# A change to a kernel

A Trainium2 kernel in raw Bass for eight cores. Each change is traced through the code before it is run; then its result is given, and at the end why.

## The inputs

From the reference program:

~~~python
D_MODEL = 1024
BATCH = 8
SEQ = 2048
DEPTH = 2
DEC_BATCH = 128
DEC_SEQ = 1
PAST_LEN = 16384
PAGE_SIZE = 128
N_MIXERS = 2
N_CONV_LAYERS = (DEPTH + 1) // 2
N_GMLP_LAYERS = DEPTH // 2
CONV_WIDTH = 31
CONV_CTX = CONV_WIDTH - 1
GMLP_CHUNK = 128
GMLP_WIDTH = 2 * D_MODEL
GMLP_GROUPS = 8
GMLP_GROUP_DIM = GMLP_WIDTH // GMLP_GROUPS
D_FF = -(-8 * D_MODEL // (3 * 256)) * 256
EPS = 1e-6
kernel_name = "hybrid_conformer_conv_chunk_gmlp_adaln_step"
def setup_inputs(seed: int = 0) -> dict:
    key = jax.random.key(seed)
    ks = iter(jax.random.split(key, 40))
    f32 = jnp.float32
    nrm = lambda shape, s: jax.random.normal(next(ks), shape, f32) * s
    gain = lambda shape: 1.0 + nrm(shape, 0.02)
    D, E, F, C, G = D_MODEL, GMLP_WIDTH, D_FF, GMLP_CHUNK, GMLP_GROUPS
    NA, NB = N_CONV_LAYERS, N_GMLP_LAYERS
    return {
        "x_prompt": nrm((BATCH, SEQ, D), 1.0),
        "x_sample": nrm((DEC_BATCH, DEC_SEQ, D), 1.0),
        "c_prompt": nrm((BATCH, D), 1.0),
        "c_sample": nrm((DEC_BATCH, D), 1.0),
        "state_conv": nrm((NA, DEC_BATCH, CONV_CTX, D), 0.5),
        "w_ada": nrm((DEPTH, D, 6 * D), 0.5 * D ** -0.5),
        "b_ada": nrm((DEPTH, 6 * D), 0.02),
        "norm_mix_g": gain((DEPTH, D)),
        "norm_ffn_g": gain((DEPTH, D)),
        "final_norm_g": gain((D,)),
        "conv_w_pw1": nrm((NA, D, 2 * D), D ** -0.5),
        "conv_b_pw1": nrm((NA, 2 * D), 0.02),
        "conv_w_dw": nrm((NA, CONV_WIDTH, D), CONV_WIDTH ** -0.5),
        "conv_b_dw": nrm((NA, D), 0.02),
        "conv_ln_g": gain((NA, D)),
        "conv_ln_b": nrm((NA, D), 0.02),
        "conv_w_pw2": nrm((NA, D, D), D ** -0.5),
        "conv_b_pw2": nrm((NA, D), 0.02),
        "gmlp_w_in": nrm((NB, D, 2 * E), D ** -0.5),
        "gmlp_b_in": nrm((NB, 2 * E), 0.02),
        "gmlp_ln_g": gain((NB, E)),
        "gmlp_ln_b": nrm((NB, E), 0.02),
        "gmlp_w_s": nrm((NB, G, C, C), C ** -0.5),
        "gmlp_b_s": gain((NB, G, C)),
        "gmlp_w_out": nrm((NB, E, D), E ** -0.5),
        "gmlp_b_out": nrm((NB, D), 0.02),
        "ffn_w_gate": nrm((DEPTH, D, F), D ** -0.5),
        "ffn_w_up": nrm((DEPTH, D, F), D ** -0.5),
        "ffn_w_down": nrm((DEPTH, F, D), F ** -0.5),
    }
~~~

## The kernel

This version passes the check below. Parts that the changes do not touch are left out, as marked.

~~~python
import contextlib
import numpy as np
import concourse.bass as bass
import concourse.mybir as mybir
from concourse.bass_utils import run_bass_kernel_spmd
F32 = mybir.dt.float32
BF16 = mybir.dt.bfloat16
I32 = mybir.dt.int32
AF = mybir.ActivationFunctionType
ALU = mybir.AluOpType
AX = mybir.AxisListType
NCORES = 8
D = 1024
KC = 8
SEQ = 2048
NT = 512
NTI = 4
NS = 16
E = 2048
EC = 16
FF = 2816
FCH = 22
CW = 31
CTX = 30
EPS = 1e-6
SLOT = 4096
NSLOT = 6
UNIT_CHUNKS = (4, 4, 4, 2, 4, 4)
NU = len(UNIT_CHUNKS)
PP_LAYOUT = [('nmg0', 8), ('nmg1', 8), ('nfg0', 8), ('nfg1', 8), ('fng', 8), ('bada0', 48), ('bada1', 48),
# ... lines 31 to 33 left out
PP_OFF = {}
# ... lines 35 to 38 left out
NPP = _o
NX = NS
SUBS = ((0, 0, 248, NX), (0, 248, 264, 0), (1, 0, NT, 0), (2, 0, NT, 0), (3, 0, NT, 0))
NSUB = len(SUBS)
LASTSUB = (1, 2, 3, 4)
def width(sub):
    return SUBS[sub][2] + SUBS[sub][3]
class Count:
    def __init__(self, known):
        self.sem = None
        self.n = 0
        self.known = known
        self.seen = {}
    def did(self, *key):
        self.n += 1
        self.seen[key] = self.n
        return self.sem, 1
    def landed(self, *key):
        self.n += 16
        self.seen[key] = self.n
        return self.sem, 16
    def mark(self, *key):
        self.seen[key] = self.n
    def at(self, *key):
        assert not self.known or key in self.known, key
        return self.sem, self.known.get(key, 1)
    def all(self):
        return self.sem, max(self.known.values(), default=1)
class Lane:
    def __init__(self, engine):
        self.engine = engine
        self.past = {}
    def wait_ge(self, sem, value):
        if self.past.get(sem.name, 0) < value:
            self.past[sem.name] = value
            self.engine.wait_ge(sem, value)
NORMS = {}
for _t in range(NTI):
    NORMS['c', _t] = dict(l=0, half=1, dst=8 * (_t % 2), rs=78.25, tm=(80.25, 82.25), chunks=False)
    NORMS['f', _t] = dict(l=0, half=2, dst=(16, 0, 8, 24.25)[_t], rs=(24.5, 74.5, 74.5, 74.5)[_t],
                          tm=((26.5, 30.5), (76.5, 80.5), (76.5, 82.5), (76.5, 82.5))[_t], chunks=False)
    NORMS['g', _t] = dict(l=1, half=1, dst=33.5 if _t % 2 == 0 else 0, rs=71.5, tm=(73.5,), chunks=True)
    NORMS['h', _t] = dict(l=1, half=2, dst=(8, 33.5, 16.25, 24.25)[_t], rs=71.5, tm=(73.5,), chunks=False)
def weight_plan():
    def unit(l, u):
        return [('g', l, u), ('u', l, u), ('d', l, u)]
# ... lines 85 to 102 left out
class Background:
    def __init__(self):
        self.q = []
    def add(self, tag, gen):
        self.q.append((tag, gen))
    def step(self, n=1):
        for _ in range(n):
            while self.q:
                if next(self.q[0][1], self) is self:
                    self.q.pop(0)
                    continue
                break
    def finish(self, tag):
        while any(t == tag for t, _ in self.q):
            for _ in self.q[0][1]:
                pass
            self.q.pop(0)
def stages():
    out = []
    emit = out.append
    bank_n = [0, 0]
    kept = set()
    bg = Background()
    def bank():
        while True:
            b = bank_n[0] % 8
            bank_n[0] += 1
            if b not in kept:
                return b
    plan = weight_plan()
    slots = [(k, None) for k in range(NSLOT)]
    where = {}
    def pump(n=99):
        while plan and slots and n:
            n -= 1
            k, old = slots.pop(0)
            key = plan.pop(0)
            where[key] = k
            emit(('load', key, k, old))
    def free(key):
        emit(('free', key))
        slots.append((where[key], key))
        pump()
    def steps(g, n):
        for _ in range(n):
            next(g, None)
    def norm(nid):
        lag = len(NORMS[nid]['tm'])
        for a in (0, 4):
            emit(('nsq', nid, a))
            yield
        yield
        if nid in (('g', 1), ('h', 1), ('h', 2), ('h', 3)):
            yield
            yield
        emit(('nsum', nid, bank()))
        yield
        emit(('nrs', nid))
        yield
        for c in range(KC):
            if c >= lag:
                emit(('nfin', nid, c - lag))
            emit(('nst', nid, c))
            yield
        for c in range(KC - lag, KC):
            emit(('nfin', nid, c))
    def final(t):
        for a in (0, 4):
            emit(('fsq', t, a))
            yield
        yield
        emit(('fsum', t, bank()))
        yield
        emit(('frs', t))
        yield
        for c in range(KC):
            emit(('fout', t, c))
            if c % 2 == 1:
                yield
    def sample_norm(nid):
        emit(('snsq', nid))
        yield
        yield
        emit(('sn', nid, bank()))
        yield
    def ada(l, j, h, b=None):
        emit(('ada', l, j, h, bank() if b is None else b))
        free(('ada', l, j, h))
        emit(('adat', l, j, h))
    def ffn_tile(l, u, sub, hid, place, tick):
        n = UNIT_CHUNKS[u]
        for hc in range(n):
            emit(('gu', l, u, sub, hc, bank(), bank(), hid, place))
            tick()
            if (l, u, sub, hc) == (1, NU - 1, NSUB - 1, 1):
                bg.step(1)
        if u == NU - 1 and sub == NSUB - 1:
            free(('g', l, u))
            free(('u', l, u))
            if l == 1:
                bg.finish(('fin', NTI - 2))
                emit(('lstart',))
                for h, m0 in ((0, 0), (0, 4), (1, 0)):
                    emit(('ldn', h, m0, [bank() for _ in range(4)], hid))
                emit(('lsum', 0, bank()))
                emit(('lrs', 0))
                emit(('ldn', 1, 4, [bank() for _ in range(4)], hid))
                emit(('lout', 0))
                emit(('lsum', 1, bank()))
# ... lines 212 to 214 left out
        for m0 in (0, 4):
            banks = [bank() for _ in range(4)]
            emit(('dn', l, u, sub, m0, banks, hid))
            for mi in range(4):
                emit(('dnx', l, u, sub, m0 + mi, banks[mi], hid))
                if mi % 2 == 1:
                    tick()
    def ffn_phase(l, before=None, halves=(), last=None, done=()):
        it = 0
        for u in range(NU):
            if before is not None:
                before(u)
            lastu = u == NU - 1
            for sub in range(NSUB):
                t = SUBS[sub][0]
                if u == 0 and sub not in done:
                    bg.finish(('f' if l == 0 else 'h', t))
                if lastu and sub > 1 and last is not None:
                    last(t - 1)
                if u > 0 or sub not in done:
                    ffn_tile(l, u, sub, it % 2, 1, lambda: bg.step(1 if sub < 2 else 2))
                it += 1
                if t in (1, 2) and 2 * u + t - 1 < len(halves):
                    ada(*halves[2 * u + t - 1])
            for k in ('d',) if lastu else ('g', 'u', 'd'):
                free((k, l, u))
        if last is not None and l == 0:
            last(NTI - 1)
    def z_tile(t):
        for j in range(KC):
            emit(('z', t, j, bank(), bank()))
            yield
    un = [0]
    def taps(p):
        emit(('u', p, un[0] % 4))
        un[0] += 1
# ... lines 251 to 269 left out
        def silu(c):
            emit(('silu', h, c))
            if c == 3:
                emit(('back', h, 0))
# ... lines 274 to 280 left out
    def finish_half(h):
        emit(('back', h, 1))
        emit(('again', h))
    def e_tile(t):
        for m in range(KC):
            emit(('e', t, m, bank()))
            yield
# ... lines 288 to 320 left out
    for _ in n0:
# ... lines 322 to 334 left out
    for j, (n, m) in enumerate(((2, 0), (1, 0), (2, 1), (2, 1), (2, 1), (2, 1), (2, 1), (1, 1))):
# ... lines 336 to 340 left out
        if j in (5, 7):
            ada(*halves.pop(0))
    bg.finish(('c', 2))
    steps(c0, 2)
    bg.add(('c', 3), norm(('c', 3)))
# ... lines 346 to 352 left out
    steps(sg, 9)
    bg.finish(('c', 3))
    for _ in c0:
        pass
# ... lines 357 to 366 left out
    for _ in ln0:
# ... lines 368 to 390 left out
    for _ in c1:
        pass
    for _ in f0:
# ... lines 394 to 399 left out
    def tick():
        steps(f1, 1)
        if ticks[0] in (3, 5, 7, 8, 9, 11, 12, 13, 14):
            steps(ln1, 1)
        ticks[0] += 1
    ffn_tile(0, 0, 0, 0, 0, tick)
    ffn_tile(0, 0, 1, 1, 0, tick)
    for _ in ln1:
        pass
    finish_half(1)
    emit(('cssc',))
    ffn_tile(0, 0, 2, 0, 0, lambda: None)
    f2, f3 = norm(('f', 2)), norm(('f', 3))
    e2 = e_tile(2)
    steps(e2, 5)
    steps(f2, 1)
    for _ in e2:
        pass
    steps(f2, 1)
    e3 = e_tile(3)
    for n in (0, 3, 3, 3, 3, 0, 0, 0):
        steps(e3, 1)
        steps(f2, n)
    bg.add(('f', 2), f2)
    steps(f3, 2)
    bg.add(('f', 3), f3)
    for h in range(2):
        free(('pw2', h))
    def before(u):
        if 1 <= u <= 3:
            emit(('gset', u - 1, bank(), bank()) if u == 3 else ('gset', u - 1))
    def last0(t):
        if t in (0, 1):
            bg.add(('g', t), norm(('g', t)))
    ffn_phase(0, before, [(1, j, h) for j in range(5) for h in (0, 1)], last0, (0, 1, 2))
    bg.finish(('g', 0))
    def bank4():
        g = bank_n[1] % 2
        bank_n[1] += 1
        return 4 * g
    def v_tile(t):
        for q in range(4):
            emit(('v', t, q, bank4()))
            if t == 1 and q in (1, 2):
                ada(1, 5, q - 1, (bank_n[1] % 2) * 4 + 3)
    sbank = 7
    def u_tile(t):
        n = [0]
        if t == 0:
            kept.add(sbank)
        for c in range(EC):
            first = [cc for cc in range(c, min(c + (4 if t == 0 and c == 0 else 2), c // 4 * 4 + 4))]
            if c % 4 == 0:
                ub = {}
            for cc in first:
                if cc not in ub:
                    ub[cc] = bank()
                    emit(('ug', t, cc, ub[cc]))
            if t == 0 and c == 0:
                emit(('sv', sbank))
            emit(('um', t, c, ub[c], bank(), n[0] % 2))
            n[0] += 1
            if t == 0 and c == 2:
                sb = bank(), bank()
                emit(('svp', *sb))
            if t == 0 and c == 5:
                emit(('svn', *sb))
            if t == 0 and c == 13:
                emit(('svm',))
# ... lines 469 to 476 left out
    def o_tile(t):
        ob = [bank(), bank()]
        if t == NTI - 1:
            for m in range(2):
                emit(('oa', t, m, ob[m]))
        for m in range(KC):
            emit(('o', t, m, ob[m] if m < 2 else bank()))
            if t == 0 and m % 2 == 1:
                emit(('so', m // 2, bank()))
            if m % 2 == 1:
                free(('wo', t, m // 2))
            bg.step(2 if t < NTI - 1 else 1)
    for _ in sample_norm('g'):
        pass
    v_tile(0)
    for t in range(NTI):
        if t == 3:
            bg.finish(('h', 0))
            bg.add(('h', 1), norm(('h', 1)))
        u_tile(t)
        if t + 1 < NTI:
            bg.finish(('g', t + 1))
            v_tile(t + 1)
            if t + 2 == NTI:
# ... lines 501 to 507 left out
        else:
            bg.finish(('h', 1))
            bg.add(('h', 2), norm(('h', 2)))
        o_tile(t)
    bg.add(('h', 3), norm(('h', 3)))
    def last1(t):
        if t == 1:
            emit(('sfsq',))
            emit(('sfin', bank()))
        bg.add(('fin', t), final(t))
    ffn_phase(1, last=last1)
    return out
def build_program():
    first = lay_program(None)[1]
    return lay_program(first)[0]
def lay_program(known):
    nc = bass.Bass("TRN2", target_bir_lowering=False)
    def din(name, shape):
        return nc.dram_tensor(name, list(shape), F32, kind="ExternalInput").ap()
    def dout(name, shape):
        return nc.dram_tensor(name, list(shape), F32, kind="ExternalOutput").ap()
    def scratch(name, shape):
        return nc.dram_tensor(name, list(shape), BF16, kind="Internal").ap()
    xp_d = din("xp", [NTI, 128, KC, NT])
    xs_d = din("xs", [128, KC, NS])
    cin_d = din("cin", [128, KC, 1 + NS])
# ... lines 534 to 557 left out
    ZD = [scratch("scr_z%d" % t, [128, 4, KC, 136]) for t in range(NTI)]
    BD = [scratch("scr_b%d" % k, [128, 4, 1024]) for k in range(4)]
    SCR = {(n, h): scratch("scr_%s%d" % (n, h), [128, 4096]) for n in ('wu', 'wo') for h in range(4)}
    def sb(name, shape, dt=F32):
        return nc.alloc_sbuf_tensor(name, list(shape), dt)
    X = sb("X", [128, KC, SEQ])
    XS = sb("XS", [128, KC, NS])[:, :, :]
    PP = sb("PP", [128, NPP])
    ONES = sb("ONESB", [128, 128], BF16)[:, :]
    CS = sb("CS", [128, KC, 1 + NS], BF16)[:, :, :]
    MOD = sb("MOD0", [128, 6, KC, 1 + NS])
    DER = sb("DER0", [128, 3, KC, 1 + NS])
    ZS = sb("ZS", [128, KC, NS])[:, :, :]
    VF = sb("VFs", [128, EC, NS])[:, :, :]
    ST2 = sb("ST2", [128, 3 * NS])
    HB1 = sb("HB1", [128, 8])
    ZL = sb("ZL", [128, KC, 32])
    WORK = (nc.sbuf_base + 31) // 32 * 32
    WEND = nc.sbuf_usable_end // 32 * 32
    TEMP = WEND - WORK - NSLOT * SLOT * 2
    PS = nc.alloc_psum_tensor("PS", [128, 8, 512], F32)
    made = {}
    def at(name, kb, shape, dt=F32):
        lo = int(kb * 1024)
        size = int(np.prod(shape[1:])) * (4 if dt == F32 else 2)
        assert lo % 32 == 0 and lo + size <= TEMP, (name, kb)
        if (name, lo) not in made:
            v = nc.alloc_sbuf_tensor_at("%s_%d" % (name, len(made)), list(shape), dt, offset=WORK + lo)
            made[name, lo] = v[tuple(slice(None) for _ in shape)]
        return made[name, lo]
    WNAME = {'ada': 'Wada', 'pw1': 'Wpw1', 'pw2': 'Wpw2', 'g': 'Wg', 'u': 'Wu', 'd': 'Wd', 'wv': 'Wv', 'wu': 'Wgu',
# ... lines 589 to 602 left out
    ORDER = stages()
    W = {}
    SLOT_OF = {}
    for st in ORDER:
# ... lines 607 to 612 left out
    def ppc(name, c):
        o, w = PP_OFF[name]
        return PP[:, o + c:o + c + 1]
    def ppv(name):
        o, w = PP_OFF[name]
        return PP[:, o:o + w]
    def xc(t, c):
        return X[:, c, t * NT:(t + 1) * NT]
    def x3(t, a=0, b=KC):
        return X[:, a:b, t * NT:(t + 1) * NT]
    def modcol(j, c):
        return MOD[:, j, c, 0:1]
    def mods(j):
        return MOD[:, j, :, 1:1 + NS]
    def dercol(j, c):
        return DER[:, j, c, 0:1]
    def ders(j):
        return DER[:, j, :, 1:1 + NS]
    o_w = PP_OFF['wdw'][0]
    WDW = PP[:, o_w:o_w + 248].rearrange("p (c k) -> p c k", c=KC)
    CIN = at("CIN", 62.5, [128, KC, 1 + NS])
    SG = at("SG", 16, [128, NT])
    ZT = at("ZT", 20, [128, 4, KC, 136], BF16)
    ZR = [at("ZR", kb, [128, 2, 4, KC, 136], BF16) for kb in (28.5, 45.5)]
    U = [at("U", 62.5 + 2.25 * i, [128, 9, 32, 4], BF16) for i in range(4)]
    YB = [at("YB", 71.5 + 2 * i, [128, NT], BF16) for i in range(2)]
    YQ = [at("YQ", 72.5 + 2 * i, [128, NT], BF16) for i in range(2)]
    WK = at("WK", 75.5, [128, 32, 9, 4], BF16)
    DE = at("DE", 77.75, [128, 32, 4], BF16)
    OQ = at("OQ", 78, [128, 128], BF16)
    CTXF = at("CTXF", 45.5, [128, KC, NS, CTX])
    SA = at("SA", 18, [128, 2 * KC, NS])
    YS = at("YS", 19, [128, KC, NS])
    HBS = at("HBS", 19.5, [128, KC, NS], BF16)
    BBS = at("BBS", 19.75, [128, KC, NS], BF16)
    BBR = [at("BBR", kb, [128, 4, KC, 256], BF16) for kb in (28.5, 45.5)]
    BBC = [[at("BBC", kb + 8 * k, [128, 4, 4, 256], BF16) for k in range(2)] for kb in (0, 28.5)]
    LN = [[at("LN", kb, [128, 256]) for kb in kbs] for kbs in ((78.25, 79.25, 80.25), (82.5, 83.5, 78.5))]
    TT = [at("TT", 78.5 + 2 * i, [128, NT]) for i in range(2)]
    TTS = at("TTS", 82.5, [128, KC, NS])
    HID = [[at("HID", kb, [128, 4, NT], BF16) for kb in kbs] for kbs in ((62.5, 66.5), (41.5, 45.5))]
    SGT = [[at("SGT", kb, [128, NT]) for kb in kbs] for kbs in ((70.5, 72.5), (49.5, 51.5))]
    SGS = [at("SGS", kb, [128, KC, NS]) for kb in (61.5, 32.5)]
    R = at("R", 57.5, [128, EC, 128])
    ROW = R[0:2, :, :].rearrange("p c t -> p (c t)")
    WT = at("WT", 65.5, [128, 8, 128], BF16)
    BVHL = at("BVHL", 67.5, [128, E], BF16)
    TRILB = at("TRILB", 75.5, [128, 128], BF16)
    VS = [at("V", kb, [128, E]) for kb in (8, 49.5)]
    VNB = at("VNB", 16.25, [128, 4, E], BF16)
    UMS = at("UMS", 32.5, [128, EC, NS], BF16)
    VBS = at("VBS", 84.25, [128, EC, NS], BF16)
    STT = [at("ST", 33.25 + 0.125 * i, [128, 32]) for i in range(2)]
    UM = at("UM", 41.5, [128, EC, NT], BF16)
    UF = [at("Uf", 75.5 + 2 * i, [128, NT]) for i in range(2)]
    MX = [at("MX", 79.5 + 2 * i, [128, NT]) for i in range(2)]
    FRS = at("fRS", 53.5, [128, NT])
    FSQ = at("fSQ", 57.5, [128, KC, NT], BF16)
    FRH = at("fRH", 53.5, [128, 2, NT // 2])
    FSH = at("fSH", 57.5, [128, 2, KC, NT // 2], BF16)
    def norm_out(nid):
        if nid in (('f', 0), ('h', 0)):
            return hf0(nid[0])[:, :, NX:NX + NT]
        return at("H" + nid[0], NORMS[nid]['dst'], [128, KC, NT], BF16)
    def hf0(half):
        return at("H" + half, NORMS[half, 0]['dst'], [128, KC, NX + NT], BF16)
    def norm_rs(nid):
        return at("RS" + nid[0], NORMS[nid]['rs'], [128, NT])
    def norm_tm(nid, c):
        tm = NORMS[nid]['tm']
        return at("TM" + nid[0], tm[c % len(tm)], [128, NT])
    SNORM = {'c': (HBS, ST2[:, 0:NS], SA[:, 0:KC, :], 0, 0),
             'f': (hf0('f')[:, :, 0:NS], ST2[:, 0:NS], at("T3S", 83, [128, KC, NS]), 2, 3),
             'g': (at("HS", 32.25, [128, KC, NS], BF16), norm_rs(('g', 0))[:, 0:NS],
                   norm_tm(('g', 0), 0)[:, 0:KC * NS].rearrange("p (c n) -> p c n", c=KC), 0, 0),
             'h': (hf0('h')[:, :, 0:NS], norm_rs(('g', 0))[:, 0:NS],
                   norm_tm(('g', 0), 0)[:, 0:KC * NS].rearrange("p (c n) -> p c n", c=KC), 2, 3)}
    HS = SNORM['g'][0]
    def vbuf(t, q):
        return VS[q % 2 if t == 0 else 0]
    def hf(l, sub):
        t, c0, n, ns = SUBS[sub]
        half = 'f' if l == 0 else 'h'
        if t:
            return norm_out((half, t))
        return hf0(half)[:, :, NX + c0 - ns:NX + c0 + n]
    names = ['pe_done', 'act_done', 'dve_done', 'pool_done']
    names += ['slot%d' % k for k in range(NSLOT)]
    names += ['cin', 'pp', 'xs', 'wk', 'de', 'oq', 'ctx', 'zs', 'csp', 'cssc', 'wst', 'tril', 'bv', 'row', 'bs', 'gv', 'ys']
    names += ['x%d' % i for i in range(5)]
    for i in range(8):
        names += ['zout%d' % i, 'zin%d' % i, 'xagain%d' % i, 'keep%d' % i]
    for i in range(4):
        names += ['bout%d' % i, 'bin%d' % i]
    names += ['y%d' % i for i in range(20)]
    C = {n: Count((known or {}).get(n, {})) for n in names}
    PE, ACT, DVE, POOL = C['pe_done'], C['act_done'], C['dve_done'], C['pool_done']
    SLOTS = [C['slot%d' % k] for k in range(NSLOT)]
    def weights(key):
        return SLOTS[SLOT_OF[key]].at(key)
    def x_there(nid, c):
        l, t = nid
        if l == 'c':
            return C['x%d' % (c // 4)].at() if t == 0 else C['x%d' % (t + 1)].at()
        if l == 'f':
            return DVE.at('e', t, c)
        if l == 'g':
            return DVE.at('dnx', 0, NU - 1, LASTSUB[t], c)
        return DVE.at('o', t, c)
    def tensor(pe):
        empty = {}
        def fill(b, who):
            for w in empty.get(b, ()):
                pe.wait_ge(*w)
            empty[b] = who
        def group(out, pairs, start=True, stop=True):
            n = len(pairs)
            for i, (a, m) in enumerate(pairs):
                ins = pe.engine.matmul(out, lhsT=a, rhs=m, start=(start and i == 0), stop=(stop and i == n - 1))
            return ins
        for st in ORDER:
            k = st[0]
            if k == 'free':
                PE.mark('free', st[1])
            elif k == 'ada':
                _, l, j, h, b = st
                key = ('ada', l, j, h)
                fill(b, [DVE.at('mod', l, j, h)])
                pe.wait_ge(*ACT.at('cs'))
                pe.wait_ge(*weights(key))
                for m in range(4):
                    ins = group(PS[:, b, m * (1 + NS):(m + 1) * (1 + NS)],
                                [(W[key][:, kc, m * 128:(m + 1) * 128], CS[:, kc, :]) for kc in range(KC)])
                ins.then_inc(*PE.did('ada', l, j, h))
            elif k == 'nsum':
                _, nid, b = st
                H = norm_out(nid)
                fill(b, [ACT.at('nln', nid)])
                pe.wait_ge(*DVE.at('ones'))
                pe.wait_ge(*ACT.at('nsq', nid, 4))
                group(PS[:, b, :], [(ONES, H[:, c, :]) for c in range(KC)]).then_inc(*PE.did('nsum', nid))
            elif k == 'sn':
                _, s, b = st
                fill(b, [ACT.at('snln', s)])
                pe.wait_ge(*ACT.at('snsq', s))
                group(PS[:, b, 0:NS], [(ONES, SNORM[s][0][:, c, :]) for c in range(KC)]).then_inc(*PE.did('sn', s))
            elif k == 'z':
                _, t, j, bg, bv = st
                H = norm_out(('c', t))
                w = W['pw1', j // 2]
                pe.wait_ge(*weights(('pw1', j // 2)))
                fill(bg, [ACT.at('z', t, j)])
                pe.wait_ge(*ACT.at('nfin', ('c', t), KC - 1))
                o = 256 + j % 2 * 128
                group(PS[:, bg, :], [(w[:, kc, o:o + 128], H[:, kc, :]) for kc in range(KC)]).then_inc(*PE.did('zg', t, j))
                o = j % 2 * 128
                fill(bv, [DVE.at('z', t, j)])
                group(PS[:, bv, :], [(w[:, kc, o:o + 128], H[:, kc, :]) for kc in range(KC)]).then_inc(*PE.did('z', t, j))
            elif k == 'dw':
                _, h, p, b = st
                c, bb = p // 2, p % 2
                fill(b, [ACT.at('dw', h, p)])
                pe.wait_ge(*DVE.at('u', h, 2 * p + 1))
                for t in (2 * h, 2 * h + 1):
                    pe.wait_ge(*C['zin%d' % (2 * t + c // 4)].at())
                for i in range(2):
                    u = U[(2 * p + i) % 4]
                    ins = group(PS[:, b, 256 * i:256 * i + 256],
                                [(u[:, d].rearrange("p i q -> p (i q)"), ZR[h][:, :, 2 * bb + i, c, 8 - d:136 - d])
                                 for d in range(9)])
                ins.then_inc(*PE.did('dw', h, p))
            elif k == 'st':
                _, h, p = st
# ... lines 786 to 804 left out
            elif k == 'sz':
                b = st[1]
                fill(b, [DVE.at('sz')])
                pe.wait_ge(*DVE.at('sn', 'c'))
                for m in range(2 * KC):
                    w, o = W['pw1', m % 8 // 2], m // 8 * 256 + m % 2 * 128
# ... lines 811 to 813 left out
            elif k in ('sln', 'svp'):
# ... lines 815 to 818 left out
                pe.wait_ge(*DVE.at(k, 'yb'))
                group(PS[:, b1, 0:NS], [(ONES, yb[:, c, :]) for c in range(n)])
                fill(b2, [DVE.at(k, 'sums')])
                pe.wait_ge(*ACT.at(k, 'yq'))
                group(PS[:, b2, 0:NS], [(ONES, yq[:, c, :]) for c in range(n)]).then_inc(*PE.did(k))
            elif k == 'se':
                b = st[1]
# ... lines 826 to 833 left out
            elif k == 'gu':
                _, l, u, sub, hc, b1, b2, hid, place = st
                H, n = hf(l, sub), width(sub)
                wg, wu = W['g', l, u], W['u', l, u]
# ... lines 838 to 840 left out
                fill(b1, [ACT.at('sg', l, u, sub, hc)])
                pe.wait_ge(*ACT.at('nfin', (half, SUBS[sub][0]), KC - 1))
                if SUBS[sub][3]:
                    pe.wait_ge(*DVE.at('sn', half))
                group(PS[:, b1, 0:n], [(wg[:, kc, cols], H[:, kc, :]) for kc in range(KC)]).then_inc(*PE.did('g', l, u, sub, hc))
                pe.wait_ge(*weights(('u', l, u)))
                fill(b2, [DVE.at('hid', l, u, sub, hc)])
                group(PS[:, b2, 0:n], [(wu[:, kc, cols], H[:, kc, :]) for kc in range(KC)]).then_inc(*PE.did('u', l, u, sub, hc))
            elif k == 'dn':
                _, l, u, sub, m0, banks, hid = st
                n, w = UNIT_CHUNKS[u], width(sub)
                wd, hd = W['d', l, u], HID[0 if (l, u) == (0, 0) and sub < 3 else 1][hid]
                pe.wait_ge(*weights(('d', l, u)))
                for mi in range(4):
                    m = m0 + mi
                    fill(banks[mi], [DVE.at('dnx', l, u, sub, m)])
                    pe.wait_ge(*DVE.at('hid', l, u, sub, n - 2))
                    group(PS[:, banks[mi], 0:w], [(wd[:, hc, m * 128:(m + 1) * 128], hd[:, hc, 0:w]) for hc in range(n - 1)],
                          stop=False)
            elif k == 'dnx':
                _, l, u, sub, m, b, hid = st
                n, w = UNIT_CHUNKS[u], width(sub)
                wd, hd = W['d', l, u], HID[0 if (l, u) == (0, 0) and sub < 3 else 1][hid]
                pe.wait_ge(*DVE.at('hid', l, u, sub, n - 1))
                group(PS[:, b, 0:w], [(wd[:, n - 1, m * 128:(m + 1) * 128], hd[:, n - 1, 0:w])],
                      start=False).then_inc(*PE.did('dnx', l, u, sub, m))
# ... lines 867 to 874 left out
            elif k == 'v':
                _, t, q, b0 = st
                H = norm_out(('g', t))
                pe.wait_ge(*ACT.at('nfin', ('g', t), KC - 1))
                pe.wait_ge(*DVE.at('bv'))
                if (t, q) == (0, 0):
# ... lines 881 to 898 left out
            elif k == 'sv':
                b = st[1]
                pe.wait_ge(*DVE.at('sn', 'g'))
                fill(b, [DVE.at('sv'), DVE.at('sum')])
                for c in range(EC):
# ... lines 904 to 906 left out
            elif k == 'ug':
                _, t, c, b = st
                H = norm_out(('g', t))
# ... lines 910 to 956 left out
            elif k == 'fsum':
                _, t, b = st
                fill(b, [ACT.at('fln', t)])
                pe.wait_ge(*ACT.at('fsq', t, 4))
                group(PS[:, b, :], [(ONES, FSQ[:, c, :]) for c in range(KC)]).then_inc(*PE.did('fsum', t))
            elif k == 'sfin':
                b = st[1]
                fill(b, [ACT.at('sfln')])
                pe.wait_ge(*ACT.at('sfsq'))
                group(PS[:, b, 0:NS], [(ONES, FSQ[:, c, 0:NS]) for c in range(KC)]).then_inc(*PE.did('sfin'))
            elif k == 'ldn':
                _, h, m0, banks, hid = st
# ... lines 969 to 971 left out
                for mi in range(4):
                    m = m0 + mi
                    fill(banks[mi], [DVE.at('ldn', h, m)])
                    pe.wait_ge(*DVE.at('hid', 1, NU - 1, NSUB - 1, n - 1))
                    group(PS[:, banks[mi], 0:256], [(W['d', 1, NU - 1][:, hc, m * 128:(m + 1) * 128], HID[1][hid][:, hc, cols])
                                                    for hc in range(n)]).then_inc(*PE.did('ldn', h, m))
            elif k == 'lsum':
                _, h, b = st
                fill(b, [ACT.at('lln', h)])
                pe.wait_ge(*ACT.at('lsq', h, 4))
                group(PS[:, b, 0:256], [(ONES, FSH[:, h, c, :]) for c in range(KC)]).then_inc(*PE.did('lsum', h))
    def scalar(act):
        a = act.engine
        def root(rs, ps, key, scale):
            a.activation(out=rs, in_=ps, func=AF.Ln, bias=EPS, scale=scale).then_inc(*ACT.did(*key))
            act.wait_ge(*ACT.at(*key))
            return a.activation(out=rs, in_=rs, func=AF.Exp, scale=-0.5)
        for st in ORDER:
# ... lines 990 to 993 left out
            elif k == 'nsq':
# ... lines 995 to 1010 left out
                H = norm_out(nid)
                a.activation(out=H[:, c:c + 4, :], in_=x3(nid[1], c, c + 4), func=AF.Square).then_inc(*ACT.did('nsq', nid, c))
            elif k == 'nrs':
                nid = st[1]
                act.wait_ge(*PE.at('nsum', nid))
                if nid[1] > 0 and nid[0] != 'f':
                    act.wait_ge(*DVE.at('nst', (nid[0], nid[1] - 1), KC - 1))
                elif nid[0] == 'g':
                    act.wait_ge(*DVE.at('hid', 0, 0, 2, 3))
                elif nid[0] == 'h':
                    act.wait_ge(*DVE.at('sn', 'h'))
                elif nid == ('f', 1):
                    act.wait_ge(*PE.at('st', 1, 15))
# ... lines 1024 to 1026 left out
            elif k == 'nfin':
# ... lines 1028 to 1035 left out
                a.activation(out=ho, in_=hi, func=AF.Identity,
                             bias=modcol(0 if n['half'] == 1 else 3, c)).then_inc(*ACT.did('nfin', nid, c))
            elif k == 'snsq':
                s = st[1]
# ... lines 1040 to 1054 left out
            elif k == 'sn':
                _, s, b = st
                act.wait_ge(*PE.at('sn', s))
                if s == 'f':
                    act.wait_ge(*DVE.at('sln'))
# ... lines 1060 to 1083 left out
            elif k == 'ln':
                h = st[1]
                mean, rs, msq = LN[h]
                act.wait_ge(*DVE.at('lnv', h))
                a.activation(out=rs, in_=msq, func=AF.Ln, bias=EPS, scale=1.0).then_inc(*ACT.did('lnln', h))
                act.wait_ge(*ACT.at('lnln', h))
                a.activation(out=rs, in_=rs, func=AF.Exp, scale=-0.5).then_inc(*ACT.did('ln', h))
            elif k == 'silu':
                _, h, c = st
# ... lines 1093 to 1099 left out
            elif k == 'e':
# ... lines 1101 to 1106 left out
                else:
                    act.wait_ge(*DVE.at('lnc', 1, KC - 1))
                    act.wait_ge(*ACT.at('nfin', ('f', 1), KC - 1))
                act.wait_ge(*DVE.at('der', 0, 1))
                a.activation(out=TT[m % 2], in_=PS[:, b, :], func=AF.Identity, bias=dercol(1, m),
# ... lines 1112 to 1120 left out
            elif k == 'sln':
                act.wait_ge(*DVE.at('sln', 'sums'))
                root(ST2[:, NS:2 * NS], ST2[:, 2 * NS:3 * NS], ('sln', 'ln'), 1.0).then_inc(*ACT.did('sln', 'rs'))
                act.wait_ge(*DVE.at('sln'))
                act.wait_ge(*PE.at('sln'))
                a.activation(out=BBS, in_=YS, func=AF.Silu).then_inc(*ACT.did('sln', 'silu'))
            elif k == 'gu':
# ... lines 1128 to 1130 left out
                if hc > 1:
                    act.wait_ge(*DVE.at('hid', l, u, sub, hc - 2))
                elif (l, u, sub) == (0, 0, 0):
                    act.wait_ge(*PE.at('st', 1, 15))
# ... lines 1135 to 1139 left out
                else:
                    pu, ps = (u, sub - 1) if sub else (u - 1, NSUB - 1)
                    act.wait_ge(*DVE.at('hid', l, pu, ps, UNIT_CHUNKS[pu] - 2 + hc))
                a.activation(out=SGT[place][hc % 2][:, 0:n], in_=PS[:, b1, 0:n], func=AF.Silu).then_inc(*ACT.did('sg', l, u, sub, hc))
            elif k == 'v':
                _, t, q, b0 = st
                for hf_ in range(2):
# ... lines 1147 to 1151 left out
                    elif q:
                        act.wait_ge(*DVE.at('hid', 0, NU - 1, NSUB - 1, UNIT_CHUNKS[-1] - 1))
                    else:
                        act.wait_ge(*PE.at('u', 0, NU - 1, 3, UNIT_CHUNKS[-1] - 1))
# ... lines 1156 to 1164 left out
            elif k == 'svn':
                act.wait_ge(*DVE.at('svn', 'sums'))
                root(ST2[:, 2 * NS:3 * NS], ST2[:, NS:2 * NS], ('svn', 'ln'), 1.0).then_inc(*ACT.did('svn', 'rs'))
            elif k == 'um':
                _, t, c, b1, b, i = st
# ... lines 1170 to 1217 left out
    def vector(dve):
        v = dve.engine
        def tt(out, in0, in1, op):
            return v.tensor_tensor(out=out, in0=in0, in1=in1, op=op)
        def ts(out, in0, s1, op0, s2=None, op1=None):
            if s2 is None:
                return v.tensor_scalar(out=out, in0=in0, scalar1=s1, scalar2=None, op0=op0)
            return v.tensor_scalar(out=out, in0=in0, scalar1=s1, scalar2=s2, op0=op0, op1=op1)
        def stt(out, in0, s, in1, op0, op1):
            return v.scalar_tensor_tensor(out=out, in0=in0, scalar=s, in1=in1, op0=op0, op1=op1)
        def step(ins, *key):
            ins.then_inc(*DVE.did(*key))
            dve.wait_ge(*DVE.at(*key))
        def wide(ap, n):
            return ap.unsqueeze(2).broadcast_to([128, n, NS])
        def deep(ap, n):
            return ap.unsqueeze(1).broadcast_to([128, n, NS])
        for st in ORDER:
            k = st[0]
            if k == 'start':
                v.memset(ONES, 1.0).then_inc(*DVE.did('ones'))
                o_b = PP_OFF['b1'][0]
                dve.wait_ge(*C['pp'].at())
# ... lines 1241 to 1258 left out
            elif k == 'nst':
# ... lines 1260 to 1266 left out
                if c >= lag:
                    dve.wait_ge(*ACT.at('nfin', nid, c - lag))
                stt(norm_tm(nid, c), xc(nid[1], c), dercol(dj, c), norm_rs(nid), ALU.mult, ALU.mult).then_inc(*DVE.did('nst', nid, c))
            elif k == 'sn':
                s = st[1]
# ... lines 1272 to 1274 left out
                if s == 'f':
                    dve.wait_ge(*ACT.at('nfin', ('c', 3), KC - 1))
                dve.wait_ge(*DVE.at('der', l, dj))
                dve.wait_ge(*DVE.at('mod', l, jsh, 1))
                step(tt(t3, XS, deep(rs, KC), ALU.mult), 'sn1', s)
                step(tt(t3, t3, ders(dj), ALU.mult), 'sn2', s)
                tt(H, t3, mods(jsh), ALU.add).then_inc(*DVE.did('sn', s))
            elif k == 'z':
                _, t, j, bg, bv = st
# ... lines 1284 to 1316 left out
            elif k == 'ln':
                h = st[1]
                mean, rs, msq = LN[h]
                dve.wait_ge(*PE.at('st', h, 15))
                dve.wait_ge(*ACT.at('nfin', ('c', 3), KC - 1))
                if h:
                    dve.wait_ge(*DVE.at('e', 1, KC - 1))
# ... lines 1324 to 1328 left out
                step(tt(rs, mean, mean, ALU.mult), 'ln4', h)
                tt(msq, msq, rs, ALU.subtract).then_inc(*DVE.did('lnv', h))
            elif k == 'lnc':
                _, h, c = st
                mean, rs, msq = LN[h]
                y = X[:, c, h * 1024:(h + 1) * 1024].rearrange("p (b s) -> p b s", b=4)
                if h:
                    dve.wait_ge(*POOL.at('lnm', h, c))
                else:
                    dve.wait_ge(*ACT.at('yq', h, 2 * c + 1))
                    step(tt(y, y, mean.unsqueeze(1).broadcast_to([128, 4, 256]), ALU.subtract), 'lnm', h, c)
                dve.wait_ge(*ACT.at('ln', h))
                tt(y, y, rs.unsqueeze(1).broadcast_to([128, 4, 256]), ALU.mult).then_inc(*DVE.did('lnc', h, c))
            elif k == 'e':
                _, t, m, b = st
# ... lines 1344 to 1346 left out
            elif k == 'sred':
                dve.wait_ge(*POOL.at('staps'))
                v.tensor_reduce(out=YS, in_=CTXF, axis=AX.X, op=ALU.add).then_inc(*DVE.did('sred'))
            elif k == 'sz':
                b = st[1]
                dve.wait_ge(*PE.at('sz'))
                dve.wait_ge(*DVE.at('sn', 'c'))
                tt(SA, PS[:, b, 0:2 * KC * NS].rearrange("p (m n) -> p m n", n=NS), wide(ppv('b1'), 2 * KC),
                   ALU.add).then_inc(*DVE.did('sz'))
# ... lines 1356 to 1364 left out
            elif k in ('sln', 'svp', 'svn'):
# ... lines 1366 to 1372 left out
                if sums:
                    dve.wait_ge(*PE.at(k))
                    step(ts(mean, PS[:, b1, 0:NS], 1.0 / dim, ALU.mult), k, 1)
                    step(tt(msq, mean, mean, ALU.mult), k, 2)
                    stt(msq, PS[:, b2, 0:NS], 1.0 / dim, msq, ALU.mult, ALU.subtract).then_inc(*DVE.did(k, 'sums'))
                if k == 'svn' and sums:
                    continue
                dve.wait_ge(*ACT.at(k, 'rs'))
                step(tt(y, y, deep(mean, n), ALU.subtract), k, 3)
                step(tt(y, y, deep(rs, n), ALU.mult), k, 4)
# ... lines 1383 to 1388 left out
            elif k == 'se':
                b = st[1]
                dve.wait_ge(*PE.at('se'))
                dve.wait_ge(*ACT.at('nfin', ('c', 3), KC - 1))
                dve.wait_ge(*DVE.at('der', 0, 1))
                step(tt(TTS, PS[:, b, 0:KC * NS].rearrange("p (c n) -> p c n", c=KC), mods(2), ALU.mult), 'se', 'read')
                step(tt(TTS, TTS, ders(1), ALU.add), 'se', 1)
                tt(XS, XS, TTS, ALU.add).then_inc(*DVE.did('se'))
            elif k == 'gu':
# ... lines 1398 to 1401 left out
                if hc == 0:
                    if hid_user[l, u, sub] is not None:
                        dve.wait_ge(*PE.at(*hid_user[l, u, sub]))
                    elif (l, u, sub) == (0, 0, 3):
                        dve.wait_ge(*C['bout2'].at())
                        dve.wait_ge(*C['bout3'].at())
                tt(HID[place][hid][:, hc, 0:n], SGT[place][hc % 2][:, 0:n], PS[:, b2, 0:n], ALU.mult).then_inc(*DVE.did('hid', l, u, sub, hc))
            elif k == 'dnx':
                _, l, u, sub, m, b, hid = st
# ... lines 1411 to 1414 left out
                if u == 0:
                    dve.wait_ge(*ACT.at('nsq', ('f' if l == 0 else 'h', t), 4))
                x, gs = xc(t, m)[:, c0:c0 + n], SGS[0 if (l, u) == (0, 0) else 1]
                ins = stt(x, PS[:, b, ns:ns + n], modcol(5, m), x, ALU.mult, ALU.add)
# ... lines 1419 to 1529 left out
            elif k == 'ldn':
                _, h, m0, banks, hid = st
                for mi in range(4):
                    m = m0 + mi
# ... lines 1534 to 1544 left out
    def gpsimd(pool):
        g = pool.engine
        going = []
        def turn():
            if len(going) >= 3:
                pool.wait_ge(*going[-3])
        def begun(c, *key):
            going.append(c.at(*key))
        for st in ORDER:
# ... lines 1554 to 1562 left out
            elif k == 'load':
                _, key, slot, old = st
                src, a, b = piece(key)
                if key[0] in ('wu', 'wo') and key[1] > 0:
                    src = SCR[key[0], key[2]]
                    pool.wait_ge(*C['keep%d' % ((0 if key[0] == 'wu' else 4) + key[2])].at())
                if old is not None:
                    pool.wait_ge(*PE.at('free', old))
                    if old[0] in ('wu', 'wo') and old[1] == 0:
                        pool.wait_ge(*C['keep%d' % ((0 if old[0] == 'wu' else 4) + old[2])].at())
                if key == ('g', 0, 0):
                    pool.wait_ge(*C['bin0'].at())
                    pool.wait_ge(*C['bin1'].at())
                turn()
                g.dma_start(out=W[key].rearrange("p a b -> p (a b)"), in_=src).then_inc(*SLOTS[slot].landed(key))
                begun(SLOTS[slot], key)
            elif k == 'taploads':
                for n, out, src in (('wk', WK, wk_d[:, :, :, :]), ('de', DE, de_d[:, :, :]), ('oq', OQ, oq_d[:, :])):
                    turn()
                    g.dma_start(out=out, in_=src).then_inc(*C[n].landed())
                    begun(C[n])
            elif k == 'staps':
                pool.wait_ge(*C['ctx'].at())
                pool.wait_ge(*C['pp'].at())
                g.tensor_tensor(out=CTXF, in0=CTXF, in1=WDW[:, :, 0:CTX].unsqueeze(2).broadcast_to([128, KC, NS, CTX]),
                                op=ALU.mult).then_inc(*POOL.did('staps'))
            elif k == 'ln' and st[1]:
                h = st[1]
                mean = LN[h][0]
                pool.wait_ge(*DVE.at('lnv', h))
                for c in range(KC):
                    y = X[:, c, h * 1024:(h + 1) * 1024].rearrange("p (b s) -> p b s", b=4)
                    pool.wait_ge(*ACT.at('yq', h, 2 * c + 1))
                    g.tensor_tensor(out=y, in0=y, in1=mean.unsqueeze(1).broadcast_to([128, 4, 256]),
                                    op=ALU.subtract).then_inc(*POOL.did('lnm', h, c))
            elif k == 'gset' and st[1] == 0:
                pool.wait_ge(*PE.at('dnx', 0, 0, 2, KC - 1))
                turn()
                g.dma_start(out=WT, in_=wsT_d[:, :, :]).then_inc(*C['wst'].landed())
                begun(C['wst'])
                pool.wait_ge(*ACT.at('nfin', ('f', 3), KC - 1))
                turn()
                g.dma_start(out=TRILB, in_=tril_d[:, :]).then_inc(*C['tril'].landed())
                begun(C['tril'])
                pool.wait_ge(*DVE.at('bv0'))
                turn()
                g.dma_start(out=BVHL[0:2, :], in_=rw_d[0:2, 0:E]).then_inc(*C['bv'].landed())
                begun(C['bv'])
    def sync(sp):
        s = sp.engine
        for st in ORDER:
            k = st[0]
            if k == 'start':
                s.dma_start(out=CIN, in_=cin_d[:, :, :]).then_inc(*C['cin'].landed())
                s.dma_start(out=PP[:, :], in_=pp_d[:, :]).then_inc(*C['pp'].landed())
                s.dma_start(out=XS, in_=xs_d[:, :, :]).then_inc(*C['xs'].landed())
            elif k == 'ctx':
                sp.wait_ge(*weights(('pw1', 2)))
                s.dma_start(out=CTXF, in_=scT_d[:, :, :, :]).then_inc(*C['ctx'].landed())
            elif k == 'z' and st[2] % 4 == 3:
                _, t, j, bg, bv = st
                h, tb, half = t // 2, t % 2, j // 4
                i = 2 * t + half
                cs = slice(4 * half, 4 * half + 4)
                sp.wait_ge(*DVE.at('z', t, j))
                if t == 0:
                    sp.wait_ge(*DVE.at('halo0'))
                s.dma_start(out=ZD[t][:, :, cs, :].rearrange("p q c s -> p q (c s)"),
                            in_=ZT[:, :, cs, :].rearrange("p q c s -> p q (c s)")).then_inc(*C['zout%d' % i].landed())
# ... lines 1632 to 1640 left out
            elif k == 'back':
# ... lines 1642 to 1650 left out
                else:
                    sp.wait_ge(*C['bout0'].at())
                    sp.wait_ge(*C['bout1'].at())
                    sp.wait_ge(*ACT.at('nfin', ('f', 0), KC - 1))
                s.dma_start(out=BBC[h][half].rearrange("p q c s -> p q (c s)"), in_=BD[i]).then_inc(*C['bin%d' % i].landed())
            elif k == 'again':
# ... lines 1657 to 1707 left out
    for st in ORDER:
# ... lines 1709 to 1726 left out
    with contextlib.ExitStack() as es:
        for n in names:
            C[n].sem = es.enter_context(nc.semaphore(n))
        block = es.enter_context(nc.Block())
        @block.tensor
        def _(e):
            tensor(Lane(e))
        @block.scalar
        def _(e):
            scalar(Lane(e))
        @block.vector
        def _(e):
            vector(Lane(e))
        @block.gpsimd
        def _(e):
            gpsimd(Lane(e))
        @block.sync
        def _(e):
            sync(Lane(e))
    return nc, {n: C[n].seen for n in names}
_NC_CACHE = {}
PERM = np.arange(128).reshape(32, 4).T.reshape(-1)
ORDER = (np.arange(NTI)[:, None] * NT + np.arange(NT).reshape(128, 4).T.reshape(1, -1)).reshape(-1)
def _cols(v):
    v = np.asarray(v, dtype=np.float32).reshape(-1, 128)
    return np.ascontiguousarray(v.T)
def kernel(x_prompt, x_sample, c_prompt, c_sample, state_conv, w_ada, b_ada, norm_mix_g, norm_ffn_g,
# ... lines 1754 to 1791 left out
    oq = np.ascontiguousarray(np.tile(np.eye(4, dtype=np.float32), (32, 32)))
# ... lines 1793 to 1824 left out
    R = res.results
# ... lines 1826 to 1838 left out
~~~

## The check

Each version is built for the chip and then run in the instruction-level simulator with its race detector on. The run must end, and the outputs must be finite and agree with the reference within bounds. A version can fail by a data race, a semaphore race, a deadlock, NaN or inf, wrong values, a read of memory that it has not written, or a refusal by the build. The simulator fills memory that was never written with NaN and refuses most reads of bytes that still belong to an earlier tile. The race detector takes semaphore waits and drains, with what follows from them, as order. Queue order serves between TensorE's matmuls and transposes, except in the row-tile case below; on another engine it does not order a compute instruction's write after an earlier compute instruction's read, whatever the distance. It also counts as data races, when nothing orders them, two engines on one PSUM bank and 32-partition quadrant, reads included; two matmuls from different row tiles of one tiling mode into one bank and quadrant; and two Pool instructions in which different Q7 cores both read or both write the same 16 partitions, the cores being counted from each operand's start partition. A wait on an engine's compute instruction covers its earlier compute instructions. Most reads of SBUF or PSUM bytes last written under another tensor's name are refused, padding included.

## Change 1, to the kernel above

~~~diff
--- before.py
+++ after.py
@@ -151,10 +151,11 @@
         for a in (0, 4):
             emit(('nsq', nid, a))
             yield
-        yield
-        if nid in (('g', 1), ('h', 1), ('h', 2), ('h', 3)):
-            yield
-            yield
+        if nid[0] in 'gh':
+            for i in range(5):
+                emit(('npre', nid, i))
+                yield
+        yield
         emit(('nsum', nid, bank()))
         yield
         emit(('nrs', nid))
@@ -678,6 +679,8 @@
         return at("H" + half, NORMS[half, 0]['dst'], [128, KC, NX + NT], BF16)
     def norm_rs(nid):
         return at("RS" + nid[0], NORMS[nid]['rs'], [128, NT])
+    def norm_pair(nid):
+        return at("PR" + nid[0], NORMS[nid]['rs'], [128, 2, NT], BF16)
     def norm_tm(nid, c):
         tm = NORMS[nid]['tm']
         return at("TM" + nid[0], tm[c % len(tm)], [128, NT])
@@ -749,6 +752,10 @@
                 H = norm_out(nid)
                 fill(b, [ACT.at('nln', nid)])
                 pe.wait_ge(*DVE.at('ones'))
+                if nid[0] in 'gh':
+                    pe.wait_ge(*POOL.at('npre', nid, 4))
+                    group(PS[:, b, :], [(ONES, norm_pair(nid)[:, i, :]) for i in range(2)]).then_inc(*PE.did('nsum', nid))
+                    continue
                 pe.wait_ge(*ACT.at('nsq', nid, 4))
                 group(PS[:, b, :], [(ONES, H[:, c, :]) for c in range(KC)]).then_inc(*PE.did('nsum', nid))
             elif k == 'sn':
@@ -1595,6 +1602,34 @@
                     pool.wait_ge(*ACT.at('yq', h, 2 * c + 1))
                     g.tensor_tensor(out=y, in0=y, in1=mean.unsqueeze(1).broadcast_to([128, 4, 256]),
                                     op=ALU.subtract).then_inc(*POOL.did('lnm', h, c))
+            elif k == 'npre':
+                _, nid, i = st
+                H, total, pair = norm_out(nid), norm_tm(nid, 0), norm_pair(nid)
+                def plus(out, in0, in1, *key, op=ALU.add):
+                    g.tensor_tensor(out=out, in0=in0, in1=in1, op=op).then_inc(*POOL.did('npre', nid, *key))
+                    pool.wait_ge(*POOL.at('npre', nid, *key))
+                if i == 0:
+                    pool.wait_ge(*ACT.at('nsq', nid, 4))
+                    if nid[1] > 0:
+                        pool.wait_ge(*ACT.at('nfin', (nid[0], nid[1] - 1), KC - 1))
+                    elif nid[0] == 'g':
+                        pool.wait_ge(*DVE.at('hid', 0, 0, 2, 3))
+                        pool.wait_ge(*ACT.at('nfin', ('f', 3), KC - 1))
+                    else:
+                        pool.wait_ge(*DVE.at('sn', 'h'))
+                        pool.wait_ge(*ACT.at('nfin', ('g', 3), KC - 1))
+                    if nid == ('g', 1):
+                        pool.wait_ge(*DVE.at('sn', 'g'))
+                    plus(total, H[:, 0, :], H[:, 1, :], 's', 1)
+                    plus(total, total, H[:, 2, :], 's', 2)
+                elif i < 4:
+                    for c in ((3, 4), (5, 6), (7,))[i - 1]:
+                        plus(total, total, H[:, c, :], 's', c)
+                    if i == 3:
+                        g.tensor_copy(out=pair[:, 0, :], in_=total).then_inc(*POOL.did('npre', nid, 'high'))
+                        pool.wait_ge(*POOL.at('npre', nid, 'high'))
+                else:
+                    plus(pair[:, 1, :], total, pair[:, 0, :], 4, op=ALU.subtract)
             elif k == 'gset' and st[1] == 0:
                 pool.wait_ge(*PE.at('dnx', 0, 0, 2, KC - 1))
                 turn()
~~~

### Trace

1. The diff, hunk by hunk.
- `norm`: for 'g' and 'h', five `('npre', nid, i)` stages, each with a yield, come after the two `nsq` stages; one plain yield follows for all. The two extra yields of g1, h1, h2 and h3 go.
- `norm_pair`: a new name "PRg"/"PRh", [128, 2, 512] BF16, at the `rs` address (71.5).
- `nsum` on PE: for g/h it waits on `POOL.at('npre', nid, 4)` and does two matmuls on the pair in place of eight on H.
- Pool: new `npre` code that reads H, accumulates fp32 in TM (73.5), writes the pair, and counts on `pool_done`.

2. Operands and space. The pair takes 2 × 512 × 2 = 2048 bytes, 71.5 to 73.5, the same bytes as `norm_rs`; `total` takes 73.5 to 75.5. Both lie in SBUF, which GpSimd may use; no PSUM operand is involved. Sums go to fp32; only the `high` copy and the final difference are rounded to BF16. PE gets BF16 for both operands. No space grows.

3. Names and first writers. H is written by ACT's `nsq` under `norm_out(nid)` and read by Pool under the same view, after `pool.wait_ge(*ACT.at('nsq', nid, 4))`, which covers the half at 0 as well. `total` is written by `'s', 1` before `'s', 2` reads it; pair half 0 is written at i = 3 and read at i = 4. Is Pool ordered with itself? Each `plus` is followed by `pool.wait_ge(*POOL.at('npre', nid, *key))`, and the copy by its own wait, so the Q7 cores are held. PE's wait on key 4 covers both halves of the pair.

4. Does ACT's `nrs` overwrite the pair too early under the name RS? It begins with `act.wait_ge(*PE.at('nsum', nid))`, which comes after both pair reads. DVE's `nst` writes TM and reads RS; by RS it follows `nrs`, hence Pool's last read of `total`. `nfin` writes H only after `nst`, so Pool's reads of H are over too. These orders hold.

5. Earlier users for g0, at 71.5 to 75.5. SGT place 0 (70.5 to 74.5) ends with `hid` (0, 0, 2, 3), which is waited on. RSf of tiles 1 to 3 (74.5 to 76.5) overlaps the top of TM; `ACT.at('nfin', ('f', 3), KC - 1)` follows the last `nst` that reads it. YB and YQ end with PE's `st`, and f1's `nrs` waits for `('st', 1, 15)` before that. All are earlier stages, so g0 makes no cycle with these waits.

6. For g1 Pool also waits: `if nid == ('g', 1): pool.wait_ge(*DVE.at('sn', 'g'))`. This protects against the sample norm, which uses RSg and TMg. Question: does `('sn', 'g')` come before or after g1's stages in ORDER? Emission must be counted.

7. Where g1 is queued. `ffn_phase(0, ...)` at u = 5 calls `last(t - 1)` for sub > 1: sub 2 has t = 1, so `last0(0)` adds g0; sub 3 has t = 2, so `last0(1)` adds g1; sub 4 calls `last0(2)`, which adds nothing. The f2 and f3 generators were finished at u = 0 by `bg.finish(('f', t))` for subs 3 and 4, so the queue holds only g0 and g1.

8. Ticks per tile. UNIT_CHUNKS[5] = 4 gives four `gu` ticks; the `dnx` loops tick at mi = 1 and 3 for two values of m0, four more. With sub ≥ 2 each is `bg.step(2)`: 16 steps per tile. One generator of g now yields 2 + 5 + 1 + 1 + 1 + 8 = 18 times (nsq, npre, plain, nsum, nrs, nst).
- Sub 2: steps 1 to 16 bring g0 through its nst 5.
- Sub 3: two steps give nst 6 and 7. The third exhausts g0 (its last `nfin`) and in the same step runs g1 to its first yield. So g1 gets 14 steps: two nsq, npre 0 to 4, the plain yield, nsum, nrs, nst 0 to 3.
- Sub 4: 16 more steps, of which g1 needs four for nst 4 to 7 and one to finish.
The lines of `ffn_tile` left out sit in the branch guarded by `sub == NSUB - 1` and cannot alter the sub 3 count.

9. Where sample norm g is emitted. `for _ in sample_norm('g'): pass` stands after `ffn_phase(0, ...)` and `bg.finish(('g', 0))`. All of g1's npre and its nsum thus precede `('sn', 'g', bank)` in ORDER. Could an unseen earlier emission satisfy the wait? `did` keeps `self.seen[key] = self.n`, so the last one counts, and the printed one is a real emission.

10. The cycle, with each engine taking its instructions in ORDER:
- Pool at `('npre', ('g', 1), 0)` waits for DVE `('sn', 'g')`.
- DVE's `nst` of g1 stands earlier in its stream than `sn` g. It needs RS from ACT's `nrs`, which waits `PE.at('nsum', ('g', 1))`.
- PE's `nsum` of g1 waits `POOL.at('npre', ('g', 1), 4)`.
- ACT's `sn` waits `PE.at('sn', 'g')`, and PE reaches that group only after `nsum` of g1.
So Pool waits for DVE, which waits through ACT and PE for Pool. DVE's own wait before `nst` is in lines left out, yet PE alone closes the ring: ACT is stuck at g1's `nrs` before its `sn`, and the sample's rs cannot be made. No schedule escapes, since the waits sit in fixed engine streams. `known` does not help: the first pass supplies the final count for `sn` g without checking order.

11. The removed yields. They only spaced g1, h1, h2 and h3; no wait went with them. The waits for h0 on `('sn', 'h')` and `nfin` g3 are beyond the stop; where h0 is queued is in left-out lines. They do not change which fault comes first.

12. Weighing. g0's accesses close, so no race is found ahead of the stop. The added wait for `('sn', 'g')` in g1 points forward in ORDER and closes a ring through PE's new wait. The forecast is a deadlock in the first pass over tile 1's norm of layer 1, certain on every schedule.

Verdict before the run: it deadlocks (chance of passing: 3 in 100).

### Result

The version deadlocked.

~~~text
DeadlockException: Deadlock detected!
simulate(): machine quiescent with 5 timeline(s) still parked — deadlock:
  Core 0: DVE waits for PE, PE waits for PL, PL waits for DVE.
  Core 0: DVE is stuck at I-15139 (EventSemaphore, just before kernel.py:1234): pe_done (Sem100) is 638 and must be >= 640. PE I-5778 (Matmult, kernel.py:734) would add 1, but comes 2 instructions after I-5776, where PE is stuck; 738 more instructions would add to it.
  Core 0: PE is stuck at I-5776 (EventSemaphore, just before kernel.py:734): pool_done (Sem103) is 18 and must be >= 27. PL I-17416 (TensorTensor, kernel.py:1609) would add 1, but comes 1 instruction after I-17415, where PL is stuck; 62 more instructions would add to it.
  Core 0: PL is stuck at I-17415 (EventSemaphore, just before kernel.py:1609): dve_done (Sem102) is 762 and must be >= 789. DVE I-15140 (TensorScalarPtr, kernel.py:1234) would add 1, but comes 1 instruction after I-15139, where DVE is stuck; 989 more instructions would add to it.
  Core 0: ACT is stuck at I-12634 (EventSemaphore, just before kernel.py:993): pe_done (Sem100) is 638 and must be >= 639. PE I-5778 (Matmult, kernel.py:734) would add 1, but comes 2 instructions after I-5776, where PE is stuck; 738 more instructions would add to it.
  Core 0: SP is stuck at I-17778 (EventSemaphore, just before kernel.py:1714): slot2 (Sem106) is 176 and must be >= 192. PL I-17438 (DMACopy, kernel.py:1584) would add 16, but comes 23 instructions after I-17415, where PL is stuck; 14 more instructions would add to it.
~~~

## Trying a fix

Steps 6 to 10 found this ring. Pool's 789 is `DVE.at('sn', 'g')`: 27 counts past 762, being 12 `dnx`, 8 `nst`, 4 `hid` and 3 for the sample norm. PE's 27 is g1's key 4. A repair must guard the first norm after `sn`, g2.

~~~diff
--- before.py
+++ after.py
@@ -1619,5 +1619,5 @@
                         pool.wait_ge(*DVE.at('sn', 'h'))
                         pool.wait_ge(*ACT.at('nfin', ('g', 3), KC - 1))
-                    if nid == ('g', 1):
+                    if nid == ('g', 2):
                         pool.wait_ge(*DVE.at('sn', 'g'))
                     plus(total, H[:, 0, :], H[:, 1, :], 's', 1)
~~~

g1 now waits only for earlier stages. The sample norm's ACT writes follow g1's `nfin`, and its DVE writes follow ACT's `sn`, so g1 stays apart from it. g2 is emitted after the sample norm, so its wait points backward. Counts and space stay equal. The main risk is h0: Pool now waits for `('sn', 'h')` earlier than `nrs` did, and the place of that stage is left out. It likely precedes h0. Chance of passing: 84 in 100.

The patched version passed the check.

The run confirms that the ring is gone and that the h0 waits, whose guess at left-out lines the forecast marked, do no harm; the patched version was not run on a chip. The patch cures the fault and gives up nothing of the change. "A repair must guard the first norm after `sn`, g2" is too strong: g2's H lies on g0's, which PE reads after `sv`, so `nsq` likely orders it already.

## Why change 1 failed

The rule comes from the code: each engine takes its instructions in `ORDER`, and `wait_ge` holds that engine's stream, so an added wait has to name a stage that can finish without the waiting one.

Before the change Pool had no part in these norms. The sample norm's ACT work came behind g1's `nfin`, and its DVE work behind ACT's `sn`.

A chip would hang as well: in the Trainium skill, the page "Debugging Trainium Hangs" names an unsatisfiable set of semaphore waits as a usual cause.

The trace in hindsight. Steps 6 to 10 decided it, and they hold. The yields recount as step 8 has them: 18 per norm, 14 of g1's in sub 3.

Step 10 takes DVE's link through `nst` and ACT; the message shows DVE waiting for PE directly, at 640. By the ticks `nsum` falls in sub 3's sixth, before `dnx` 4, so DVE stops ahead of `nst` 0. The ring is the same.

Step 8's dismissal of the left-out lines in `ffn_tile` is borne out by the 27 missing DVE counts. Step 11's h0 queueing rests on left-out lines; the patched version ran with the h0 waits kept.

To carry over. When a change makes one engine wait on another's stage, place both stages in the emission order, counting background steps, and check that no engine on the way to the awaited stage needs the waiting engine first.
